# A change to a kernel

A Trainium2 kernel in Tile. Each change is traced through the code before it is run; then its result is given, and at the end why.

## The inputs

From the reference program:

~~~python
D_MODEL = 1024
BATCH = 1
SEQ = 512
DEPTH = 1
CHUNK = 64
Q_BLOCK = 128
N_MEM = 256
EPS = 1e-6
GLA_HEADS = 4
GLA_DK = D_MODEL // 16
GLA_DV = D_MODEL // 8
GLA_LOWRANK = 16
GLA_TAU = 16.0
FOX_HEADS = 8
FOX_DH = D_MODEL // 16
MEM_HEADS = 4
MEM_DH = D_MODEL // 8
D_FF = 4 * D_MODEL
N_BRANCH = 3
GLA_K = GLA_HEADS * GLA_DK
GLA_V = GLA_HEADS * GLA_DV
FOX_W = FOX_HEADS * FOX_DH
MEM_W = MEM_HEADS * MEM_DH
PROJ_SIZES = (GLA_K, GLA_K, GLA_V, GLA_V, GLA_LOWRANK, FOX_W, FOX_W, FOX_W, FOX_HEADS, MEM_W, N_BRANCH * D_MODEL)
D_IN = 2 * GLA_K + 2 * GLA_V + GLA_LOWRANK + 3 * FOX_W + FOX_HEADS + MEM_W + N_BRANCH * D_MODEL
kernel_name = "hybrid_gla_fox_memory_gated_block"
_drawn_inputs = setup_inputs
def setup_inputs(seed: int = 0) -> dict:
    key = jax.random.key(seed)
    ks = jax.random.split(key, 20)
    f32 = jnp.float32
    def nrm(k, shape, fan_in):
        return jax.random.normal(k, shape, f32) * (fan_in ** -0.5)
    def gain(k, shape):
        return 1.0 + 0.02 * jax.random.normal(k, shape, f32)
    L = DEPTH
    return {
        "x": jax.random.normal(ks[0], (BATCH, SEQ, D_MODEL), f32),
        "mem": jax.random.normal(ks[1], (BATCH, N_MEM, D_MODEL), f32),
        "g_mix": gain(ks[2], (L, D_MODEL)),
        "w_in": nrm(ks[3], (L, D_MODEL, D_IN), D_MODEL),
        "w_alpha_up": nrm(ks[4], (L, GLA_LOWRANK, GLA_K), GLA_LOWRANK),
        "b_alpha": 0.02 * jax.random.normal(ks[5], (L, GLA_K), f32),
        "b_forget": jax.random.uniform(ks[6], (L, FOX_HEADS), f32, 1.0, 5.0),
        "g_gla_head": gain(ks[7], (L, GLA_HEADS, GLA_DV)),
        "g_mem": gain(ks[8], (L, D_MODEL)),
        "w_mem_kv": nrm(ks[9], (L, D_MODEL, 2 * MEM_W), D_MODEL),
        "w_gla_o": nrm(ks[10], (L, GLA_V, D_MODEL), GLA_V),
        "w_fox_o": nrm(ks[11], (L, FOX_W, D_MODEL), FOX_W),
        "w_mem_o": nrm(ks[12], (L, MEM_W, D_MODEL), MEM_W),
        "w_out": nrm(ks[13], (L, D_MODEL, D_MODEL), D_MODEL),
        "g_ffn": gain(ks[14], (L, D_MODEL)),
        "w_ff1": nrm(ks[15], (L, D_MODEL, D_FF), D_MODEL),
        "w_ff2": nrm(ks[16], (L, D_FF, D_MODEL), D_FF),
        "g_final": gain(ks[17], (D_MODEL,)),
    }
def setup_inputs(seed=0):
    import zlib
    import numpy as np
    out = dict(_drawn_inputs(seed))
    spreads = {}
    factors = {'g_mix': 3.76,
     'b_alpha': 8.0,
     'g_gla_head': 23.076,
     'g_mem': 8.0,
     'g_ffn': 11.998,
     'g_final': 8.231}
    for name, (base, spread) in spreads.items():
        noise = np.random.default_rng([zlib.crc32(name.encode()), seed]).standard_normal(out[name].shape)
        drawn = base * np.exp(spread * noise) if base else spread * noise
        out[name] = __import__('jax').numpy.asarray(drawn.astype(out[name].dtype))
    for name, factor in factors.items():
        out[name] = (out[name] * factor).astype(out[name].dtype)
    return out
~~~

## The kernel

This version passes the check below. Parts that the changes do not touch are left out, as marked.

~~~python
from contextlib import ExitStack
from functools import partial
from itertools import chain, islice
import concourse.bass as bass
import concourse.tile as tile
from concourse import mybir
from concourse._compat import with_exitstack
F32 = mybir.dt.float32
F32R = mybir.dt.float32r
U8 = mybir.dt.uint8
BF16 = mybir.dt.bfloat16
AF = mybir.ActivationFunctionType
ALU = mybir.AluOpType
AX = mybir.AxisListType
P = 128
D = 1024
S = 512
M = 256
KT = D // P
NT = S // P
NF = 32
EPS = 1e-6
NEG = -1e30
LINE = 128
OFF = {"gq": 0, "gk": 256, "gv": 512, "gg": 1024, "ga": 1536, "fq": 1552, "fk": 2064,
       "fv": 2576, "ff": 3088, "mq": 3096, "gate_gla": 3608, "gate_fox": 4632, "gate_mem": 5656}
def chunk_list():
# ... lines 28 to 37 left out
    L += [("N", "w_in", 2 * j, OFF["gv"]) for j in range(4)]
    for n, c in (("gg", 4), ("mq", 4)):
        L += [("T", "w_in", OFF[n] + P * j) for j in range(c)]
    for g, o in (("gate_fox", "w_fox_o"), ("gate_mem", "w_mem_o"), ("gate_gla", "w_gla_o")):
        for j in range(KT):
            L.append(("T", "w_in", OFF[g] + P * j))
            if j % 2 == 0:
                L.append(("O", o, j // 2))
# ... lines 46 to 52 left out
def hybrid_block(ctx, tc, chunks, wst, xT, memT, xN, cols, gffn, gfin, wup, cst, out):
    nc = tc.nc
    PSUM = bass.MemoryType.PSUM
    index = {c: i for i, c in enumerate(chunks)}
    uid = [0]
    def nm(s):
        uid[0] += 1
        return f"{s}_{uid[0]}"
    cp = ctx.enter_context(tc.tile_pool(name="const", bufs=1))
    wp = ctx.enter_context(tc.tile_pool(name="weights", bufs=3))
    pmm = ctx.enter_context(tc.tile_pool(name="pmm", bufs=4, space=PSUM))
    pa = ctx.enter_context(tc.tile_pool(name="pa", bufs=4, space=PSUM))
    dram = ctx.enter_context(tc.tile_pool(name="dram", bufs=1, space=bass.MemoryType.DRAM))
    def pool(name, side=None, bufs=1):
        return tc.tile_pool(name=name, bufs=bufs, side=side, reuse_waits="tile")
    def mmt(shape=None):
        return pmm.tile(shape or [P, 512], F32, tag="mm", name=nm("mm"))
    def at_(shape=None):
# ... lines 71 to 83 stand in the diff
    tsum = {(n, q): dram.tile([2, P, 1024], F32, name=f"T{n}_{q}") for q in range(1, 4) for n in (1, 2, 3, 4)}
    def sum_ops():
        for q in range(1, 4):
            for n, src, add in ((1, "11", 0), (3, "12", 0), (1, "12", 1), (3, "22", 1), (2, 1, 0), (2, "22", 1), (4, 2, 0),
                                (4, "21", 1)):
                i = index["F", q, 0, src] if isinstance(src, str) else None
                yield tsum[n, q], tsum[src, q] if i is None else wst[i:i + 2], add
    sums = sum_ops()
    chunk_n = [0]
    def next_sum(after):
        chunk_n[0] += 1
        op = next(sums, None) if chunk_n[0] > 8 and chunk_n[0] % 2 else None
        if op is not None:
            to, src, add_ = op
            if add_:
                d = nc.gpsimd.dma_start(to, src, accum_op=ALU.add, max_dma_last_dim=8192)
            else:
                d = nc.gpsimd.dma_start(to, src)
# ... lines 102 to 108 left out
    def split_w(raw):
        hi = wp.tile([P, 1024], F32R, tag="hi", name=nm("whi"))
        lo = wp.tile([P, 1024], F32R, tag="lo", name=nm("wlo"))
        cast = nc.scalar.copy(hi, raw)
        nc.vector.tensor_tensor(lo, raw, f(hi), op=ALU.subtract)
# ... lines 114 to 118 left out
        nc.tensor.matmul(ps, lh, rh, start=start, stop=False)
        nc.tensor.matmul(ps, lh, rl, start=False, stop=False)
        nc.tensor.matmul(ps, ll, rh, start=False, stop=stop)
    def gT(key, rhi, rlo, evac, n=S):
        hi, lo = (t.rearrange("p (k c) -> p k c", k=KT) for t in (get_w(key) if isinstance(key[0], str) else key))
        ps = mmt()
# ... lines 125 to 129 left out
    def gN(keys, lhs, nt, mk, evac, tail=1, get=None):
        pss = [mk() for _ in range(nt)]
        n = len(keys)
        steps = [[j] for j in range(n - tail)] + [list(range(n - tail, n))]
        for js in steps:
            ws = {j: [t.rearrange("p (k c) -> p k c", k=2) for t in (get or get_w)(keys[j])] for j in js}
            for t in range(nt):
                for j in js:
                    for kk in range(2):
                        k = 2 * j + kk
                        a, b = lhs(k, slice(t * P, (t + 1) * P))
                        mm3(pss[t], a, b, ws[j][0][:, kk, :], ws[j][1][:, kk, :], k == 0, k == 2 * n - 1)
                        if k == 2 * n - 1:
                            evac(t, pss[t])
                        yield
    def run(*gens):
# ... lines 146 to 159 stand in the diff
    def split(hi, lo, src):
        nc.scalar.copy(hi, src)
        return nc.vector.tensor_tensor(lo, src, f(hi), op=ALU.subtract).ins
    def sq_cols(pool_, src, n, k, accs, pool_ks, tag):
        e = 1 if k in pool_ks else 0
        eng = nc.gpsimd if e else nc.vector
        if accs[e] is None:
            accs[e] = pool_.tile([P, n], F32, tag=f"{tag}_acc{e}", name=nm("acc"))
            nc.scalar.activation(accs[e], src[:, k, :], AF.Square)
        else:
            sq = pool_.tile([P, n], F32, tag=f"{tag}_sq{e}", name=nm("sq"), bufs=2)
            nc.scalar.activation(sq, src[:, k, :], AF.Square)
            eng.tensor_tensor(accs[e], accs[e], sq, op=ALU.add)
    def rms_cols(pool_, accs, n):
        accs = [a for a in accs if a is not None]
        ps = at_()
        for t in range(n // P):
            for i, a in enumerate(accs):
                nc.tensor.matmul(ps[:, t:t + 1], a[:, t * P:(t + 1) * P], ones[:, 0:1], start=i == 0, stop=i == len(accs) - 1)
        return rsqrt(pool_, ps[:, :n // P], 1.0 / D, n // P)
    def rsqrt(pool_, ss, inv, n):
        ms = pool_.tile([P, n], F32, tag="ms", name=nm("ms"), bufs=2)
        r = pool_.tile([P, n], F32, tag="rr", name=nm("rr"), bufs=2)
        nc.vector.tensor_scalar(ms, ss, inv, EPS, op0=ALU.mult, op1=ALU.add)
        nc.gpsimd.tensor_tensor(r, ms, mhalf[:, :n], op=ALU.pow)
        return r
    def bcast_rows(pool_, r, n, rb):
        ps = at_()
        for t in range(n // P):
            dg = pool_.tile([P, P], F32, tag="dg", name=nm("dg"), bufs=2)
            nc.scalar.mul(dg, ident, r[:, t:t + 1])
            nc.tensor.matmul(ps[:, t * P:(t + 1) * P], ones, dg, start=True, stop=True)
        nc.scalar.copy(rb, ps[:, :n])
# ... lines 193 to 196 left out
    uhi = up.tile([P, KT, S], F32R, tag="uhi", name="uhi")
    ulo = up.tile([P, KT, S], F32R, tag="ulo", name="ulo")
# ... lines 199 to 202 left out
    gkT = [gp.tile([P, S], F32, name=f"gkT{j}") for j in range(2)]
    gqT = [gp.tile([P, S], F32, name=f"gqT{j}") for j in range(2)]
    gv = gp.tile([P, NT, 512], F32, name="gv")
    sg = [gp.tile([P, S], F32, name=f"sg{j}") for j in range(4)]
    ofh = [ofp.tile([P, S], F32R, name=f"ofh{j}") for j in range(4)]
    ofl = [ofp.tile([P, S], F32R, name=f"ofl{j}") for j in range(4)]
# ... lines 209 to 212 left out
    with pool("front") as fp:
        rmb = gv[:, 0, 0:M]
        rxb = fp.tile([P, S], F32, name="rxb")
        memr = fp.tile([P, KT, M], F32, name="memr")
        xr = fp.tile([P, KT, S], F32, name="xr")
        pre = {}
        def lead(key, n, i):
            if key not in pre:
                late = index[key] > 2
                pre[key] = [(fp if late else wp).tile([P, 1024], F32, tag="lead" if late else "raw", name=nm("raw"),
                                                      bufs=2 if late else 3)]
                pre[key] += [wp.tile([P, 1024], F32R, tag=g, name=nm(g)) for g in ("hi", "lo")]
            sl = slice(i * 1024 // n, (i + 1) * 1024 // n)
            raw, hi, lo = (t[:, sl] for t in pre[key])
            nc.sync.dma_start(raw, wst[index[key]][:, sl])
            nc.scalar.copy(hi, raw)
            nc.vector.tensor_tensor(lo, raw, f(hi), op=ALU.subtract)
# ... lines 230 to 235 left out
        ps = at_()
        for _ in range(12):
            nc.tensor.matmul(ps, wz[:, :P], wz, start=True, stop=True)
        nc.scalar.activation(warm, warm, AF.Exp)
        nc.sync.dma_start(cols_s, cols)
        macc, xacc = [None, None], [None, None]
        for j in range(4):
            nc.sync.dma_start(memr[:, 2 * j:2 * j + 2], memT[:, 2 * j:2 * j + 2])
            for k in (2 * j, 2 * j + 1):
                nc.scalar.mul(mxh[:, k, :], memr[:, k, :], gmem[:, k:k + 1])
                nc.vector.scalar_tensor_tensor(mxl[:, k, :], memr[:, k, :], gmem[:, k:k + 1], f(mxh[:, k, :]),
                                               op0=ALU.mult, op1=ALU.subtract)
                if k == 2 * j:
# ... lines 249 to 262 stand in the diff
        get_plain = get_w
        def get_first(key):
            return pre[key][1:] if key in pre else get_plain(key)
        get_w = get_first
        UP = (2, 5)
        def mk_evac(h):
            raw = mk_raw(h)
            nc.vector.tensor_tensor(raw, raw, rmb, op=ALU.mult)
            split(mkh[:, h, :], mkl[:, h, :], raw)
        def mk_raw(h):
            return gkT[h // 2][:, (h % 2) * M:(h % 2) * M + M]
        def mk_proj(h):
            run(gT(("T", "w_mem_kv", P * h), mxh, mxl, lambda ps: nc.scalar.copy(mk_raw(h), ps[:, :M]), n=M))
            for k in (2 * h, 2 * h + 1):
                sq_cols(fp, xr, S, k, xacc, (1, 2, 3), "x")
                if k in UP:
                    nc.scalar.mul(xr[:, k, :], xr[:, k, :], gmix[:, k:k + 1])
        def mv_evac(t, ps):
            nc.scalar.mul(gqT[t], ps, rm[:, t:t + 1])
        mk_proj(0)
        mk_proj(1)
        rm = rms_cols(fp, macc, M)
# ... lines 285 to 291 stand in the diff
        rx = rms_cols(fp, xacc, S)
        for _ in range(5):
            next(mv)
        bcast_rows(fp, rx, S, rxb)
        for k in range(KT):
            ut = fp.tile([P, S], F32, tag="ut", name=nm("ut"), bufs=3)
            if k in UP:
                nc.gpsimd.tensor_tensor(ut, xr[:, k, :], rxb, op=ALU.mult)
            else:
                nc.vector.scalar_tensor_tensor(ut, xr[:, k, :], gmix[:, k:k + 1], rxb, op0=ALU.mult, op1=ALU.mult)
            u_end = split(uhi[:, k, :], ulo[:, k, :], ut)
        run(mv)
        get_w = get_plain
        def mem_split():
            for h in range(4):
                mk_evac(h)
            for t in range(2):
                split(mvh[:, t, :], mvl[:, t, :], gqT[t])
    with pool("fox") as xp:
        gaT = xp.tile([P, S], F32, tag="tt", name="gaT")
        def low_rank():
# ... lines 313 to 315 left out
            nc.scalar.copy(both, raw)
            low = slice(64, P)
            nc.vector.tensor_tensor(w3[:, :, low], raw3[:, :, low], f(w3[:, :, low]), op=ALU.subtract)
# ... lines 319 to 334 left out
        def decay_logs():
            for t in range(NT):
                z = at_()[:, :264]
# ... lines 338 to 343 left out
            nc.vector.tensor_tensor(lf, lf, ab[:, :, 256:], op=ALU.subtract)
            nc.vector.tensor_tensor(la, la, ab[:, :, :256], op=ALU.subtract)
        def decay_sums():
            ps = at_()
# ... lines 348 to 358 left out
        def decay_rows():
            psT = at_()
            nc.tensor.transpose(psT[:32, :P], Fc.rearrange("p t h -> p (t h)"), ident)
            nc.scalar.mul(nF, psT[:32, :P], -1.0)
            for t, (i, j) in enumerate(SLOTS):
                src = nF[8 * t:8 * t + 8, :]
                for b in (i, j):
                    if b is not None:
                        nc.scalar.dma_start(dF[:, b, :], src)
        V = xp.tile([P, NT, 8, 64], F32, name="V")
        PT = [xp.tile([P, 1280], F32, name=f"PT{e}") for e in range(2)]
        Pts = [[xp.tile([P, P * (i + 1)], F32, name=f"P{e}{i}") for i in range(NT)] for e in range(2)]
        QK = {}
        half = [slice(64 * e, 64 * e + 64) for e in range(2)]
        def fox_pair(j):
            Q, K = QK[j] = [[xp.tile([P, S], F32R, tag=f"{a}{b}", name=nm(a), bufs=2) for b in "hl"] for a in "QK"]
            def q_evac(ps):
                nc.scalar.mul(Q[0], ps, 0.125)
                nc.vector.scalar_tensor_tensor(Q[1], ps, 0.125, f(Q[0]), op0=ALU.mult, op1=ALU.subtract)
            yield from proj(OFF["fq"] + P * j, q_evac)
            yield from proj(OFF["fk"] + P * j, lambda ps: split(*K, ps))
        live = {}
        def fox_rows(j):
            live["F", j] = []
            for e in range(2):
                h = 2 * j + e
                F = xp.tile([P, 8, P], F32, tag="nFb", name=nm("nFb"), bufs=4)
                nc.scalar.dma_start(F[:, :7, :], dF[h:h + 1, :7, :].to_broadcast([P, 7, P]))
                diag = F[:, 2:8, :].rearrange("p (a b) c -> p a b c", a=2)[:, :, 0:2, :]
                m = cmask.rearrange("p (a b c) -> p a b c", a=1, b=1).to_broadcast([P, 2, 2, P])
                nc.gpsimd.tensor_tensor(diag, diag, m, op=ALU.add)
                live["F", j].append(F)
            live["s", j] = [[xp.tile([P, NT], F32, tag=f"{n}{e}", name=nm(n), bufs=2) for n in ("mx", "rs", "ri")]
                            for e in range(2)]
        def fox_scores(j, i):
            (qh, ql), (kh, kl) = QK[j]
            n = P * (i + 1)
            w = max(n, 256)
            sl = slice(i * P, (i + 1) * P)
            pss = [at_() for _ in range(2)]
            for a, (q, k) in enumerate(((qh, kh), (qh, kl), (ql, kh))):
                for e in range(2):
                    nc.tensor.matmul(pss[e][:, :w], q[half[e], sl], k[half[e], :w], start=a == 0, stop=a == 2)
            for e in range(2):
                F, Pt, ps = live["F", j][e], Pts[e][i], pss[e]
                mx, rs, ri = live["s", j][e]
                shape = "p (a b c) -> p a b c"
                if i == 3:
                    x, y, z = F.rearrange("p (a b) c -> p a b c", a=2)[:, :, 0:2, :],                         ps.rearrange(shape, a=2, b=2), Pt.rearrange(shape, a=2, b=2)
                elif i == 1:
                    x, y, z = F[:, 0:6, :].rearrange("p (a b) c -> p a b c", a=2)[:, :, 0, :],                         ps[:, :n].rearrange("p (a c) -> p a c", a=2), Pt.rearrange("p (a c) -> p a c", a=2)
                else:
                    x = F[:, 0:3, :] if i else F[:, 6:7, :]
                    x, y, z = x.rearrange("p a c -> p (a c)"), ps[:, :n], Pt
                nc.vector.tensor_tensor_reduce(out=z, in0=y, in1=x, scale=-1.0, scalar=3e38,
                                               op0=ALU.add, op1=ALU.min, accum_out=mx[:, i:i + 1])
                nc.scalar.activation(Pt, Pt, AF.Exp, bias=mx[:, i:i + 1], scale=-1.0, accum_out=rs[:, i:i + 1])
            for e in range(2):
# ... lines 417 to 435 stand in the diff
                for e in range(2):
                    nc.tensor.matmul(po[half[e], kt * P:], V[:, kt, 2 * j + e, :], PT[e][:, c0:c0 + S - kt * P],
                                     start=kt == 0, stop=kt == 3, skip_group_check=True)
            split(ofh[j], ofl[j], po)
        def v_evac(t, ps):
            nc.scalar.copy(V[:, t, :, :].rearrange("p h d -> p (h d)"), ps)
        def gla_q(j):
            return proj(OFF["gq"] + P * j, lambda ps: nc.scalar.mul(gqT[j], ps, 0.125))
        def gla_k(j):
            return proj(OFF["gk"] + P * j, lambda ps: nc.scalar.copy(gkT[j], ps))
        def gla_g(j):
            def evac(ps):
                tt = xp.tile([P, S], F32, tag="tt", name=nm("tt"))
                nc.scalar.activation(tt, ps, AF.Tanh, scale=0.5)
                nc.vector.scalar_tensor_tensor(sg[j], tt, 1.0, ps, op0=ALU.add, op1=ALU.mult)
                nc.vector.tensor_scalar(sg[j], sg[j], ghead[:, j:j + 1], 0.5, op0=ALU.mult, op1=ALU.mult)
# ... lines 452 to 454 left out
        pair = fox_pair(0)
        with tc.issue_after(u_end):
            next(pair)
            mem_split()
        run(pair)
        decay_logs()
        fv = v_chunks(OFF["fv"], v_evac)
        run(islice(fv, 14))
        decay_sums()
        run(islice(fv, 2))
        decay_rows()
# ... lines 466 to 486 stand in the diff
    edge.tile([P, 112], F32, name="edge_pad")
    mp = mst.enter_context(pool("merge", side="right"))
    acc = [mp.tile([P, S], F32, name=f"acc{j}") for j in range(KT)]
    ogp = mst.enter_context(pool("ogla", side="right"))
    ogh = [ogp.tile([P, S], F32R, name=f"ogh{j}") for j in range(4)]
    ogl = [ogp.tile([P, S], F32R, name=f"ogl{j}") for j in range(4)]
    omst = ExitStack()
    omp = omst.enter_context(pool("omem", side="right"))
    omh = [omp.tile([P, S], F32R, name=f"omh{j}") for j in range(4)]
    oml = [omp.tile([P, S], F32R, name=f"oml{j}") for j in range(4)]
    def branch(gate, wo, oh, ol, n, last=None):
        cur = {}
        def gate_evac(ps):
            cur["th"] = th = mp.tile([P, S], F32, tag="th", name=nm("th"))
            nc.scalar.activation(th, ps, AF.Tanh, scale=0.5)
        for j in range(KT):
            yield from gT(("T", "w_in", OFF[gate] + P * j), uhi, ulo, gate_evac)
            th = cur["th"]
            if j % 2 == 0:
                ow = [t.rearrange("p (j k c) -> p j k c", j=2, k=4) for t in get_w(("O", wo, j // 2))]
            py = mmt()
            for k in range(4):
                mm3(py, ow[0][:, j % 2, k, :], ow[1][:, j % 2, k, :], oh[k], ol[k], k == 0, k == 3)
                if k < 3:
                    yield
            if n == 0:
                nc.vector.scalar_tensor_tensor(acc[j], th, 1.0, py, op0=ALU.add, op1=ALU.mult)
            else:
                nc.vector.scalar_tensor_tensor(th, th, 1.0, py, op0=ALU.add, op1=ALU.mult)
                nc.gpsimd.tensor_tensor(acc[j], acc[j], th, op=ALU.add)
            if last is not None:
                h, l = last
                nc.scalar.mul(h[:, j, :], acc[j], 0.5)
                nc.vector.scalar_tensor_tensor(l[:, j, :], acc[j], 0.5, f(h[:, j, :]), op0=ALU.mult, op1=ALU.subtract)
            yield
    with pool("mematt") as ap:
        sc = float(P) ** -0.5
        st = {}
        def mem_q(h):
            def evac(ps):
                st["q", h] = [ap.tile([P, S], F32R, tag=g, name=nm(g), bufs=2) for g in ("qh", "ql")]
                split(*st["q", h], ps)
            return proj(OFF["mq"] + P * h, evac)
        def mem_scores(h):
            qh, ql = st["q", h]
            mx = ap.tile([P, NT], F32, tag="mx", name=nm("mx"), bufs=2)
            rs = ap.tile([P, NT], F32, tag="rs", name=nm("rs"), bufs=2)
            ri = ap.tile([P, NT], F32, tag="ri", name=nm("ri"), bufs=2)
            if h == 0:
                ap.tile([P, LINE - 48], F32, name="stat_pad")
            Pm = st["p", h] = ap.tile([P, NT, M], F32, tag="Pm", name=nm("Pm"), bufs=2)
            for g in range(2):
                ps = at_([P, 2, M])
                for i in range(2):
                    sl = slice((2 * g + i) * P, (2 * g + i + 1) * P)
                    mm3(ps[:, i, :], qh[:, sl], ql[:, sl], mkh[:, h, :], mkl[:, h, :], True, True)
                m2 = mx[:, 2 * g:2 * g + 2]
                nc.vector.tensor_reduce(m2, ps, axis=AX.X, op=ALU.max)
                nc.vector.tensor_scalar(m2, m2, -sc, None, op0=ALU.mult)
# ... lines 546 to 550 left out
            for t in range(NT):
                nc.vector.tensor_scalar(Pm[:, t, :], Pm[:, t, :], ri[:, t:t + 1], None, op0=ALU.mult)
        def mem_turn(h):
            Pm = st["p", h]
            ph, pl = st["t", h] = [ap.tile([P, 2, S], F32R, tag=g, name=nm(g), bufs=1) for g in ("ph", "pl")]
            for m in range(2):
                pt = at_()
                for t in range(NT):
                    nc.tensor.transpose(pt[:, t * P:(t + 1) * P], Pm[:, t, m * P:(m + 1) * P], ident)
                split(ph[:, m, :], pl[:, m, :], pt)
        def mem_values(h):
            ph, pl = st["t", h]
            po = at_()
            for m in range(2):
                sl = slice(h * P, (h + 1) * P)
                mm3(po, mvh[:, m, sl], mvl[:, m, sl], ph[:, m, :], pl[:, m, :], m == 0, m == 1)
            split(omh[h], oml[h], po)
        run(mem_q(0))
        steps = []
        for h in range(6):
# ... lines 571 to 619 stand in the diff
                    for e in range(2):
                        h = 2 * j + e
                        nc.tensor.matmul(pv[o][half[e], t, :], kdT[half[o], t, half[e]], gv[half[o], t, h * P:(h + 1) * P],
                                         start=True, stop=True)
            nc.vector.tensor_copy(prev[:, 1, :], pv[0][:, 0, :])
# ... lines 625 to 664 stand in the diff
            on = gs["o", h]
# ... lines 666 to 681 stand in the diff
    hN = [hp.tile([P, D], F32, name=f"h{t}") for t in range(NT)]
    hss = small(hp, 2 * NT, "hss").rearrange("p (t c) -> p t c", c=2)
    gf = hp.tile([P, D], F32, tag="gf", name="gf")
    nc.sync.dma_start(gf, gffn)
    def sumsq(sq, src, t, c, n):
        nc.scalar.activation(sq, src[:, 512 * c:512 * c + 512], AF.Square, accum_out=hss[:, t, n:n + 1])
        if n == 0:
            nc.vector.tensor_scalar(hss[:, t, 0:1], hss[:, t, 0:1], 1.0 / D, EPS, op0=ALU.mult, op1=ALU.add)
    def rms_tile(pool_, t):
        ms = pool_.tile([P, 1], F32, tag="ms", name=nm("ms"), bufs=2)
        r = pool_.tile([P, 1], F32, tag="rr", name=nm("rr"), bufs=2)
        nc.vector.tensor_scalar(ms, hss[:, t, 1:2], 1.0 / D, hss[:, t, 0:1], op0=ALU.mult, op1=ALU.add)
        nc.gpsimd.tensor_tensor(r, ms, mhalf[:, :1], op=ALU.pow)
        return r
    u2 = [up.tile([P, 4, 4, 256], F32R, tag=g, name=n) for g, n in (("uhi", "u2h"), ("ulo", "u2l"))]
    with pool("outp") as op_:
        mh = op_.tile([P, KT, S], F32R, name="mh")
        ml = op_.tile([P, KT, S], F32R, name="ml")
        for t in range(NT):
            nc.sync.dma_start(hN[t], xN[t * P:(t + 1) * P, :])
        run(branch("gate_gla", "w_gla_o", ogh, ogl, 2, last=(mh, ml)))
# ... lines 703 to 706 left out
        def res_evac(c):
            def go(t, ps):
                cs = slice(512 * c, 512 * c + 512)
                nc.vector.tensor_tensor(hN[t][:, cs], hN[t][:, cs], ps, op=ALU.add)
                sumsq(op_.tile([P, 512], F32, tag="hsq", name=nm("hsq"), bufs=2), hN[t], t, c, c)
                if c == 1:
                    r = rms_tile(op_, t)
                    un[t] = op_.tile([P, D], F32, tag="un", name=nm("un"), bufs=2)
                    for g in range(2):
                        gs_ = slice(512 * g, 512 * g + 512)
                        nc.vector.scalar_tensor_tensor(un[t][:, gs_], hN[t][:, gs_], r, gf[:, gs_], op0=ALU.mult, op1=ALU.mult)
            return go
        un = {}
        def own_w(key):
            hi, lo = (op_.tile([P, 1024], F32R, tag=g, name=nm(g), bufs=4) for g in ("fhi", "flo"))
# ... lines 722 to 725 left out
        run(gN([("N", "w_out", 2 * j, 0) for j in range(4)], of(mh, ml), NT, at_, res_evac(0)))
        c1 = gN([("N", "w_out", 2 * j, 512) for j in range(4)], of(mh, ml), NT, mmt, res_evac(1), tail=4, get=out_w)
        run(islice(c1, 24))
        ws = [[t.rearrange("p (k c) -> p k c", k=KT) for t in own_w(("T", "w_ff1", P * j))] for j in range(2)]
        def u2_turn(t):
            for g in range(2):
                pt = at_([P, 4, P])
                for k in range(4):
                    nc.tensor.transpose(pt[:, k, :], un[t][:, (4 * g + k) * P:(4 * g + k + 1) * P], ident)
                sl = slice(t % 2 * P, t % 2 * P + P)
                last = split(*(x[:, 2 * g + t // 2, :, sl] for x in u2), pt)
                nc.scalar.copy(plain[t // 2, g].rearrange("p (k t) -> p k t", k=4)[:, :, sl], pt)
            return last
        first = [mmt() for _ in ws]
        def half(j, i, ks=range(KT)):
            sl = slice(256 * i, 256 * i + 256)
            for k in ks:
                mm3(first[j][:, sl], ws[j][0][:, k, :], ws[j][1][:, k, :], *(x[:, 2 * (k // 4) + i, k % 4, :] for x in u2),
                    k == 0, k == KT - 1)
        u2_turn(0)
        run(islice(c1, 5))
        u2_turn(1)
        run(c1)
        u2_turn(2)
        half(0, 0)
        half(1, 0, range(4))
        norm_end = u2_turn(3)
        half(1, 0, range(4, KT))
        half(0, 1)
        half(1, 1)
    ORDER = (1, 2, 5, 6, 3, 7, 4)
    with pool("ff") as yp:
# ... lines 758 to 765 left out
            return yp.tile([P, S], F32, tag="sq", name=nm("sq"), bufs=2)
        def sub(to, x, y):
            nc.vector.tensor_tensor(to, x, y, op=ALU.subtract)
        def add(to, x, op=ALU.add):
# ... lines 770 to 790 left out
        def plain_evac(j, ps):
            i, a, to = j // 4, j % 4 // 2, od if j % 2 else ev
            sq = scratch()
# ... lines 794 to 799 left out
        def plain_tile(j):
# ... lines 801 to 808 left out
            to = ps.rearrange("p (h t) -> p h t", h=2)
# ... lines 810 to 813 left out
        def u2_sums():
# ... lines 815 to 818 left out
            for k in range(2):
                sl = slice(512 * k, 512 * k + 512)
# ... lines 821 to 928 left out
        def factor(q, n, i):
            if n in (2, 3):
                return ring(wst[index["B", q, i, {2: "21", 3: "22"}[n]]])
            to, x = {1: (b11, None), 5: (b11, "12"), 6: (b11, "22"), 7: (b12, "22"), 4: (b11, "21")}[n]
            if x is not None:
                send(to[i], wst[index["B", q, i, x]])
            return split_b(to[i])
        def second_product(q):
            for at, n in enumerate(ORDER):
                keep = n in (1, 5)
                if not keep:
                    ps = [mmt() for _ in range(2)]
                else:
                    ps = held.setdefault(n, [at_() for _ in range(2)] if q == 0 else None)
                end = q == NQ - 1 and n == ORDER[-1]
                for js in ([[0, 1]] if end else [[0], [1]]):
                    w = {i: [x.rearrange("p (k c) -> p k c", k=2) for x in factor(q, n, i)] for i in js}
                    for t in range(2):
                        for i in js:
                            for k in range(2):
                                sl = slice(256 * k + t * P, 256 * k + t * P + P)
                                mm3(ps[t], ch[i][:, LEFT[n], sl], cl[i][:, LEFT[n], sl], w[i][0][:, k, :], w[i][1][:, k, :],
                                    i == k == 0 and not (keep and q), i == k == 1 and (not keep or q == NQ - 1))
                        if js[-1] == 1 and not (keep and q < NQ - 1):
# ... lines 953 to 971 left out
        for q in range(1, NQ):
            first_product(q, 0)
            load_blocks(q)
            if q == NQ - 1:
                gl = hp.tile([P, D], F32, tag="gf", name="gl")
                nc.sync.dma_start(gl, gfin)
                for t in range(2):
                    add(C(1, 0, t), R7[t])
                    add(C(1, 1, t), R7[t], ALU.subtract)
            first_product(q, 1)
            second_product(q)
def layout(inputs):
    import numpy as np
    W = {n: np.asarray(inputs[n])[0] for n in ("w_in", "w_mem_kv", "w_gla_o", "w_fox_o", "w_mem_o", "w_out", "w_ff1", "w_ff2")}
    x = np.asarray(inputs["x"])[0]
    mem = np.asarray(inputs["mem"])[0]
    chunks = chunk_list()
    wst = np.zeros((len(chunks), P, 1024), np.float32)
    for i, c in enumerate(chunks):
# ... lines 991 to 994 left out
        elif c[0] == "B":
            _, q, h, (kh, ch) = c
            j = 8 * q + 4 * h + int(kh) - 1
            cs = slice(512 * (int(ch) - 1), 512 * int(ch))
            for n in range(2):
                wst[i, :, 512 * n:512 * n + 512] = W["w_ff2"][(j + 2 * n) * P:(j + 2 * n + 1) * P, cs]
        elif c[0] == "F":
            _, q, h, (kh, ch) = c
            ks = slice(512 * (int(kh) - 1), 512 * int(kh))
# ... lines 1004 to 1007 left out
        elif c[0] == "O":
            wst[i] = W[c[1]][:, 256 * c[2]:256 * c[2] + 256].reshape(4, P, 2, P).transpose(1, 2, 0, 3).reshape(P, -1)
        else:
            g = wst[i].reshape(P, KT, P)
            g[:, :, 0:16] = W["w_in"][:, OFF["ga"]:OFF["ga"] + 16].reshape(KT, P, 16).transpose(1, 0, 2)
            g[:, :, 32:40] = W["w_in"][:, OFF["ff"]:OFF["ff"] + 8].reshape(KT, P, 8).transpose(1, 0, 2)
# ... lines 1014 to 1020 stand in the diff
    cols[48, 20] = 1.0
    wup = np.zeros((P, 264), np.float32)
    for o in (0, 64):
        wup[o:o + 16, 0:256] = np.asarray(inputs["w_alpha_up"])[0]
        wup[o + 32:o + 40, 256:264] = np.eye(8, dtype=np.float32)
    wup[48, 0:256] = np.asarray(inputs["b_alpha"])[0]
    wup[48, 256:264] = np.asarray(inputs["b_forget"])[0]
# ... lines 1028 to 1042 stand in the diff
        "gfin": np.ascontiguousarray(np.broadcast_to(np.asarray(inputs["g_final"]), (P, D))),
        "wup": wup, "cst": cst,
    }
    return chunks, arrays
def build(chunks, arrays):
    import concourse.bacc as bacc
    nc = bacc.Bacc("TRN2", target_bir_lowering=False, num_devices=1)
    args = [nc.dram_tensor(f"in_{n}_dram", a.shape, mybir.dt.from_np(a.dtype), kind="ExternalInput").ap()
            for n, a in arrays.items()]
    out = nc.dram_tensor("out_0_dram", (S, D), F32, kind="ExternalOutput").ap()
# ... lines 1053 to 1056 left out
def kernel(**inputs):
# ... lines 1058 to 1061 left out
    return r.results[0]["out_0_dram"].reshape(1, S, D)
~~~

## The check

Each version is built for the chip and then run in the instruction-level simulator with its race detector on. The run must end, and the outputs must be finite and agree with the reference within bounds. A version can fail by a data race, a semaphore race, a deadlock, NaN or inf, wrong values, a read of memory that it has not written, or a refusal by the build. The simulator fills memory that was never written with NaN and refuses most reads of bytes that still belong to an earlier tile. Tile gives a tile its slot at its first write; tiles of one tag take their slots in the order in which the code first writes them, while other ready work may be reordered; a deadlock over slots is found when the kernel is built. The race detector takes semaphore waits and drains, with what follows from them, as order. Queue order serves between TensorE's matmuls and transposes, except in the row-tile case below; on another engine it does not order a compute instruction's write after an earlier compute instruction's read, whatever the distance. It also counts as data races, when nothing orders them, two engines on one PSUM bank and 32-partition quadrant, reads included; two matmuls from different row tiles of one tiling mode into one bank and quadrant; and two Pool instructions in which different Q7 cores both read or both write the same 16 partitions, the cores being counted from each operand's start partition. A wait on an engine's compute instruction covers its earlier compute instructions. Most reads of SBUF or PSUM bytes last written under another tensor's name are refused, padding included.

## Change 1, to the kernel above

~~~diff
--- before.py
+++ after.py
@@ -71,13 +71,13 @@
         return pa.tile(shape or [P, 512], F32, tag="a", name=nm("a"))
     def f(ap):
         return ap.bitcast(F32)
-    cst_s = cp.tile([P, 7 * P + 8], F32, name="cst_s")
-    cols_s = cp.tile([P, 24], F32, name="cols_s")
-    msk_s = cp.tile([P, 2, P], U8, name="msk_s")
+    cst_s = cp.tile([P, 6 * P], F32, name="cst_s")
+    cols_s = cp.tile([P, 32], F32, name="cols_s")
+    msk_s = cp.tile([P, 256], U8, name="msk_s")[:, :64]
     wup_s = cp.tile([P, 264], F32, name="wup_s")
     ident, ones, tri, tri64 = (cst_s[:, i * P:(i + 1) * P] for i in range(4))
-    cmask = cst_s[:, 6 * P:7 * P]
-    mhalf = cst_s[:, 7 * P:7 * P + 8]
+    cmask = cst_s[:, 4 * P:5 * P]
+    mhalf = cst_s[:, 5 * P + 64:6 * P]
     gmix, gmem, ghead, ones_row = cols_s[:, 0:8], cols_s[:, 8:16], cols_s[:, 16:20], cols_s[:, 20:21]
     def small(pool_, n, tag, name=None, bufs=1):
         return pool_.tile([P, LINE], F32, tag=tag, name=name or nm(tag), bufs=bufs)[:, :n]
@@ -146,14 +146,12 @@
         for g in gens:
             for _ in g:
                 pass
-    def weave(steps, units, *gens):
+    def weave(steps, *gens):
         fill = chain(*gens)
-        done = 0
-        for i, st in enumerate(steps):
-            st()
-            due = units * (i + 1) // len(steps)
-            while done < due and next(fill, fill) is not fill:
-                done += 1
+        for units, *fns in steps:
+            for st in fns:
+                st()
+            run(islice(fill, units))
         run(fill)
     def of(hi, lo):
         return lambda k, sl: (hi[:, k, sl], lo[:, k, sl])
@@ -249,14 +247,14 @@
                     lead(chunks[0], 4, j)
         lead(chunks[1], 1, 0)
         nc.sync.dma_start(cst_s[:, :2 * P], cst[:, :2 * P])
-        nc.sync.dma_start(cst_s[:, 7 * P:], cst[:, 7 * P:])
+        nc.sync.dma_start(cst_s[:, 5 * P:], cst[:, 5 * P:])
         lead(chunks[2], 1, 0)
         for j in range(4):
             nc.sync.dma_start(xr[:, 2 * j:2 * j + 2], xT[:, 2 * j:2 * j + 2])
             if j == 1:
                 lead(chunks[3], 1, 0)
         lead(chunks[4], 1, 0)
-        nc.sync.dma_start(cst_s[:, 2 * P:7 * P], cst[:, 2 * P:7 * P])
+        nc.sync.dma_start(cst_s[:, 2 * P:5 * P], cst[:, 2 * P:5 * P])
         nc.sync.dma_start(wup_s, wup)
         for k in range(KT):
             sq_cols(fp, memr, M, k, macc, range(KT), "m")
@@ -285,7 +283,7 @@
         mk_proj(2)
         bcast_rows(fp, rm, M, rmb)
         mk_proj(3)
-        nc.vector.tensor_copy(msk_s.rearrange("p a b -> p (a b)"), cst_s[:, 4 * P:6 * P])
+        nc.vector.tensor_copy(msk_s, cst_s[:, 5 * P:5 * P + 64])
         mv = gN([("N", "w_mem_kv", 2 * j, 512) for j in range(4)], of(mxh, mxl), 2, mmt, mv_evac)
         for _ in range(2):
             next(mv)
@@ -417,19 +415,22 @@
                 mx, rs, ri = live["s", j][e]
                 nc.vector.reciprocal(ri[:, i:i + 1], rs[:, i:i + 1])
                 nc.vector.tensor_scalar(Pts[e][i], Pts[e][i], ri[:, i:i + 1], None, op0=ALU.mult)
-        def fox_turn(e):
-            Ps, pt = Pts[e], PT[e]
-            b0, b1, b2 = at_(), at_(), at_()
-            for i in range(NT):
-                nc.tensor.transpose(b0[:, i * P:(i + 1) * P], Ps[i][:, 0:P], ident)
-            nc.scalar.copy(pt[:, 0:512], b0)
-            for i in range(1, NT):
-                nc.tensor.transpose(b1[:, (i - 1) * P:i * P], Ps[i][:, P:2 * P], ident)
-            nc.tensor.transpose(b1[:, 3 * P:], Ps[3][:, 3 * P:], ident)
-            nc.vector.tensor_copy(pt[:, 512:1024], b1)
-            for i in range(2, NT):
-                nc.tensor.transpose(b2[:, (i - 2) * P:(i - 1) * P], Ps[i][:, 2 * P:3 * P], ident)
-            nc.scalar.copy(pt[:, 1024:1280], b2[:, :256])
+        def fox_turn():
+            for e in range(2):
+                Ps, pt = Pts[e], PT[e]
+                b0, b1 = at_(), at_()
+                for i in range(NT):
+                    nc.tensor.transpose(b0[:, i * P:(i + 1) * P], Ps[i][:, 0:P], ident)
+                nc.scalar.copy(pt[:, 0:512], b0)
+                for i in range(1, NT):
+                    nc.tensor.transpose(b1[:, (i - 1) * P:i * P], Ps[i][:, P:2 * P], ident)
+                nc.tensor.transpose(b1[:, 3 * P:], Ps[3][:, 3 * P:], ident)
+                nc.vector.tensor_copy(pt[:, 512:1024], b1)
+            b2 = at_()
+            for e in range(2):
+                for i in range(2, NT):
+                    nc.tensor.transpose(b2[:, (2 * e + i - 2) * P:(2 * e + i - 1) * P], Pts[e][i][:, 2 * P:3 * P], ident)
+                nc.scalar.copy(PT[e][:, 1024:1280], b2[:, 256 * e:256 * e + 256])
         def fox_values(j):
             po = at_()
             for kt, c0 in enumerate((0, 512, 1024, 896)):
@@ -466,21 +467,20 @@
         run(fv)
         run(fox_pair(1))
         gvg = v_chunks(OFF["gv"], lambda t, ps: nc.scalar.copy(gv[:, t, :], ps))
-        def step(fn, *a):
-            if fn is fox_scores:
-                for i in a[1:]:
-                    fn(a[0], i)
-                if a[1] == 2 and a[0] < 3:
-                    fox_rows(a[0] + 1)
-            else:
-                fn(*a)
+        def scores(j, i):
+            fox_scores(j, i)
+            fox_scores(j, i + 1)
+            if i and j < 3:
+                fox_rows(j + 1)
+        fox_rows(0)
         steps = []
-        for j in range(5):
-            for fn, *a in ((fox_turn, 0), (fox_turn, 1), (fox_scores, j, 0, 1), (fox_scores, j, 2, 3), (fox_values, j - 1)):
-                if (j < 4) if fn is fox_scores else (j > 0):
-                    steps.append(partial(step, fn, *a))
-        fox_rows(0)
-        weave(steps, 128, gla_k(0), gla_k(1), gla_q(0), gla_q(1), fox_pair(2), fox_pair(3), gvg,
+        for j in range(4):
+            if j:
+                steps.append((9, fox_turn))
+            steps.append((9, partial(scores, j, 0)))
+            steps.append((14, partial(scores, j, 2)) + ((partial(fox_values, j - 1),) if j else ()))
+        steps += [(9, fox_turn), (0, partial(fox_values, 3))]
+        weave(steps, gla_k(0), gla_k(1), gla_q(0), gla_q(1), fox_pair(2), fox_pair(3), gvg,
               *[gla_g(j) for j in range(4)])
     mst = ExitStack()
     edge = mst.enter_context(pool("edge", side="right"))
@@ -571,49 +571,40 @@
             for fn, i in ((mem_values, h - 2), (mem_turn, h - 1), (lambda i: run(mem_q(i)), h + 1), (mem_scores, h)):
                 if 0 <= i < 4:
                     steps.append(partial(fn, i))
-        weave(steps, 96, branch("gate_fox", "w_fox_o", ofh, ofl, 0))
+        weave([(6, st) for st in steps], branch("gate_fox", "w_fox_o", ofh, ofl, 0))
     kvst.close()
     ofst.close()
     with pool("gla") as lp:
         NC = 8
-        qpos, qneg = (lp.tile([P, S], F32, name=n) for n in ("qpos", "qneg"))
-        kdT = lp.tile([P, NT, P], F32, name="kdT")
         half = [slice(64 * e, 64 * e + 64) for e in range(2)]
         gs = {}
         def decays(j):
             pb = at_()
             for t in range(NT):
                 nc.tensor.matmul(pb[:, t * P:(t + 1) * P], la[:, t, j * P:(j + 1) * P], tri64, start=True, stop=True)
-            ep = lp.tile([P, S], F32, tag="ep", name=nm("ep"))
-            en = lp.tile([P, S], F32, tag="en", name=nm("en"))
-            bl = small(lp, NC, "bl").rearrange("p (c o) -> p c o", o=1)
-            dec = small(lp, NC, "dec")
-            ek = lp.tile([P, NC, 64], F32, tag="ek", name=nm("ek"))
-            pb3 = pb.rearrange("p (c t) -> p c t", c=NC)
+            ep, en, ek, kn, kp = (lp.tile([P, S], F32, name=f"{n}{j}") for n in ("ep", "en", "ek", "kn", "kp"))
+            bl = small(lp, NC, f"bl{j}").rearrange("p (c o) -> p c o", o=1)
+            dec = small(lp, NC, f"dec{j}")
+            ek3, pb3 = (x.rearrange("p (c t) -> p c t", c=NC) for x in (ek, pb))
             nc.vector.tensor_copy(bl, pb3[:, :, 63:64])
-            nc.vector.tensor_tensor(ek, pb3, bl.to_broadcast([P, NC, 64]), op=ALU.subtract)
+            nc.vector.tensor_tensor(ek3, pb3, bl.to_broadcast([P, NC, 64]), op=ALU.subtract)
             nc.scalar.activation(ep, pb, AF.Exp)
             nc.scalar.activation(en, pb, AF.Exp, scale=-1.0)
             nc.scalar.activation(ek, ek, AF.Exp, scale=-1.0)
             nc.scalar.activation(dec, bl.rearrange("p c o -> p (c o)"), AF.Exp)
-            kn = lp.tile([P, S], F32, tag="kn", name=nm("kn"))
-            kp = lp.tile([P, S], F32, tag="kp", name=nm("kp"))
-            kd = lp.tile([P, S], F32, tag="kd", name=nm("kd"))
-            nc.vector.tensor_tensor(kd, gkT[j], ek.rearrange("p c t -> p (c t)"), op=ALU.mult)
-            nc.vector.tensor_tensor(kn, gkT[j], en, op=ALU.mult)
-            nc.vector.tensor_tensor(kp, gkT[j], ep, op=ALU.mult)
-            nc.vector.tensor_tensor(qpos, gqT[j], ep, op=ALU.mult)
-            nc.vector.tensor_tensor(qneg, gqT[j], en, op=ALU.mult)
-            gs["d", j] = dec, kn, kp, kd
+            for to, x, y in ((ek, gkT, ek), (kn, gkT, en), (kp, gkT, ep), (ep, gqT, ep), (en, gqT, en)):
+                nc.vector.tensor_tensor(to, x[j], y, op=ALU.mult)
+            gs["d", j] = dec, ek, ((kn, ep), (kp, en))
         def key_turn(j):
-            kd = gs["d", j][3]
+            kd = gs["d", j][1]
             pk = at_([P, NT, P])
             for t in range(NT):
                 nc.tensor.transpose(pk[:, t, :], kd[:, t * P:(t + 1) * P], ident)
-            nc.scalar.copy(kdT, pk)
+            gs["k", j] = lp.tile([P, NT, P], F32, name=f"kdT{j}")
+            nc.scalar.copy(gs["k", j], pk)
         def states(j):
-            dec = gs["d", j][0]
-            prev = gs["s", j] = lp.tile([P, NC, P], F32, tag="prev", name=nm("prev"))
+            dec, kdT = gs["d", j][0], gs["k", j]
+            prev = gs["s", j] = lp.tile([P, NC, P], F32, name=f"prev{j}")
             pv = [at_([P, 4, P]) for _ in range(2)]
             for t in range(NT):
                 for o in range(2):
@@ -625,40 +616,42 @@
             for c in range(1, NC - 1):
                 nc.vector.scalar_tensor_tensor(prev[:, c + 1, :], prev[:, c, :], dec[:, c:c + 1], pv[c % 2][:, c // 2, :],
                                                op0=ALU.mult, op1=ALU.add)
-        def gla_scores(j, m):
-            _, kn, kp, _ = gs["d", j]
-            kk, qq = ((kn, qpos), (kp, qneg))[m]
-            if m == 0:
-                gs["a", j] = [lp.tile([P, NT, P], F32, tag="at", name=nm("at"), bufs=2) for _ in range(2)]
-                for at in gs["a", j]:
-                    nc.gpsimd.memset(at, 0.0)
-            ps = [at_([P, NT, P]) for _ in range(2)]
+        def gla_scores(j):
+            at = gs["a", j] = lp.tile([P, 2, NT, 64], F32, name=f"at{j}")
+            for m, (kk, qq) in enumerate(gs["d", j][2]):
+                ps = at_([P, 2, NT, 64])
+                for t in range(NT):
+                    for o in range(2):
+                        sl = slice(t * P + 64 * o, t * P + 64 * o + 64)
+                        for e in range(2):
+                            nc.tensor.matmul(ps[half[o], e, t, :], kk[half[e], sl], qq[half[e], sl], start=True, stop=True)
+                if m == 0:
+                    nc.scalar.copy(at, ps)
+                else:
+                    nc.vector.copy_predicated(at.rearrange("p e t c -> p (e t) c"),
+                                              msk_s.rearrange("p (a c) -> p a c", a=1).to_broadcast([P, 2 * NT, 64]),
+                                              ps.rearrange("p e t c -> p (e t) c"))
+        def gla_values(j):
+            at, prev, qpos = gs["a", j], gs["s", j], gs["d", j][2][0][1]
+            pos = [at_([P, NT, P]) for _ in range(2)]
             for t in range(NT):
-                sl = slice(t * P, (t + 1) * P)
                 for e in range(2):
-                    nc.tensor.matmul(ps[e][:, t, :], kk[half[e], sl], qq[half[e], sl], start=True, stop=True)
-            for e in range(2):
-                nc.vector.copy_predicated(gs["a", j][e], msk_s[:, m:m + 1, :].to_broadcast([P, NT, P]), ps[e])
-        def gla_values(j):
-            ats, prev = gs["a", j], gs["s", j]
-            pos = [at_([P, NT, P]) for _ in range(2)]
-            for e in range(2):
-                h = 2 * j + e
-                for t in range(NT):
-                    nc.tensor.matmul(pos[e][:, t, :], ats[e][:, t, :], gv[:, t, h * P:(h + 1) * P], start=t == 0, stop=t == 0,
-                                     skip_group_check=True)
+                    h = 2 * j + e
+                    for o in range(2):
+                        nc.tensor.matmul(pos[e][half[o], t, :], at[half[o], e, t, :], gv[half[o], t, h * P:(h + 1) * P],
+                                         start=t == 0, stop=t == 0, skip_group_check=True)
             for c in range(1, NC):
                 for e in range(2):
                     nc.tensor.matmul(pos[e][half[c % 2], c // 2, :], qpos[half[e], 64 * c:64 * c + 64], prev[half[e], c, :],
                                      start=False, stop=True, skip_group_check=True)
             for e in range(2):
                 h, po = 2 * j + e, pos[e]
-                sq = lp.tile([P, NT, P], F32, tag="sq", name=nm("sq"))
+                sq = lp.tile([P, NT, P], F32, tag="sq", name=nm("sq"), bufs=2)
                 ss = lp.tile([P, NT], F32, tag="ss", name=nm("ss"), bufs=2)
                 nc.scalar.activation(sq, po, AF.Square)
                 nc.vector.tensor_reduce(ss, sq, axis=AX.X, op=ALU.add)
                 r = rsqrt(lp, ss, 1.0 / P, NT)
-                on = gs["o", h] = lp.tile([P, NT, P], F32, tag="on", name=nm("on"), bufs=2)
+                on = gs["o", h] = lp.tile([P, NT, P], F32, name=f"on{h}")
                 for t in range(NT):
                     nc.vector.tensor_scalar(on[:, t, :], po[:, t, :], r[:, t:t + 1], None, op0=ALU.mult)
         def gla_turn(h):
@@ -666,16 +659,14 @@
             pt = at_()
             for t in range(NT):
                 nc.tensor.transpose(pt[:, t * P:(t + 1) * P], on[:, t, :], ident)
-            og = lp.tile([P, S], F32, tag="og", name=nm("og"))
+            og = lp.tile([P, S], F32, tag="og", name=nm("og"), bufs=2)
             nc.vector.tensor_tensor(og, pt, sg[h], op=ALU.mult)
             split(ogh[h], ogl[h], og)
-        def idle(_):
-            pass
-        steps = [partial(fn, *i) for fn, *i in (
-            (decays, 0), (idle, 0), (idle, 0), (key_turn, 0), (gla_scores, 0, 0), (states, 0), (gla_scores, 0, 1), (idle, 0),
-            (gla_values, 0), (decays, 1), (gla_turn, 0), (gla_turn, 1), (key_turn, 1), (gla_scores, 1, 0), (states, 1),
-            (gla_scores, 1, 1), (idle, 0), (gla_values, 1), (gla_turn, 2), (gla_turn, 3))]
-        weave(steps, 96, branch("gate_mem", "w_mem_o", omh, oml, 1))
+        def call(units, fn, *js):
+            return (units, *(partial(fn, j) for j in js))
+        steps = [call(20, decays, 0, 1), call(0, key_turn, 0), call(8, gla_scores, 0), call(0, key_turn, 1), call(8, gla_scores, 1),
+                 call(16, states, 0, 1), call(22, gla_values, 0, 1), call(0, gla_turn, *range(4))]
+        weave(steps, branch("gate_mem", "w_mem_o", omh, oml, 1))
     gst.close()
     omst.close()
     hp = ctx.enter_context(pool("h"))
@@ -1014,7 +1005,7 @@
             g[:, :, 64:] = g[:, :, :64]
     def tl(a):
         return np.ascontiguousarray(a.T.reshape(KT, P, -1).transpose(1, 0, 2))
-    cols = np.zeros((P, 24), np.float32)
+    cols = np.zeros((P, 32), np.float32)
     cols[:, 0:8] = np.asarray(inputs["g_mix"])[0].reshape(KT, P).T
     cols[:, 8:16] = np.asarray(inputs["g_mem"])[0].reshape(KT, P).T
     cols[:, 16:20] = np.asarray(inputs["g_gla_head"])[0].T
@@ -1028,15 +1019,14 @@
     s = np.arange(P)[:, None]
     t = np.arange(P)[None, :]
     same = (s // 64) == (t // 64)
-    cst = np.zeros((P, 7 * P + 8), np.float32)
+    cst = np.zeros((P, 6 * P), np.float32)
     cst[:, 0:P] = np.eye(P)
     cst[:, P:2 * P] = 1.0
     cst[:, 2 * P:3 * P] = s <= t
     cst[:, 3 * P:4 * P] = np.where(same & (s <= t), 1.0 / 16.0, 0.0)
-    cst[:, 4 * P:5 * P] = same & (s <= t)
-    cst[:, 5 * P:6 * P] = same & (s > t)
-    cst[:, 6 * P:7 * P] = np.where(t > s, NEG, 0.0)
-    cst[:, 7 * P:7 * P + 8] = -0.5
+    cst[:, 4 * P:5 * P] = np.where(t > s, NEG, 0.0)
+    cst[:, 5 * P:5 * P + 64] = s % 64 > t[:, :64]
+    cst[:, 5 * P + 64:] = -0.5
     arrays = {
         "wst": wst, "xT": tl(x), "memT": tl(mem), "xN": np.ascontiguousarray(x), "cols": cols,
         "gffn": np.ascontiguousarray(np.broadcast_to(np.asarray(inputs["g_ffn"])[0], (P, D))),
~~~

### Trace

1. The hunks, in order.
- Constants: `cst_s` becomes 768 columns, `cols_s` 32, `msk_s` a 64-column view; `cmask` and `mhalf` move.
- `weave` takes a unit count per step.
- The two `cst` DMAs and the `msk_s` copy get new ranges.
- `fox_turn` handles both heads, with one shared PSUM tile `b2` (tag `a`).
- The fox and memory-attention step lists are rebuilt.
- `decays`, `key_turn`, `states`: tiles shared by both `j` become named tiles per `j`; three of the five products are written in place.
- `gla_scores`: one PSUM tile `ps` of shape `[P, 2, NT, 64]` per `m`, 64×64 matmuls, then a copy or `copy_predicated`.
- `gla_values`: matmuls split by `o` into `pos[e]`; `sq` and `og` get two buffers, `on` is named per head.
- New GLA step list; host `cols` and `cst` relaid.

2. Are all constants written before they are read? The DMAs cover columns 0:256, 640:768 and 256:640, which is all 768. Host side: `cmask` at 512:640, the mask at 640:704, -0.5 at 704:768. `mhalf = cst_s[:, 5 * P + 64:6 * P]` is 704:768, 64 wide, and `rsqrt` slices at most 4. `tensor_copy(msk_s, cst_s[:, 5 * P:5 * P + 64])` writes the 64 bytes that `copy_predicated` later reads. `cols` is 32 wide on both sides. The ranges agree.

3. Fox step order. For j=1 the order is `fox_turn`, `scores(1,0)`, `scores(1,2)`, `fox_values(0)`. `fox_turn` reads pair 0's `Pts` before `scores(1,0)` overwrites them. `fox_values(0)` reads `PT` before the next `fox_turn`. Units before `scores(2,0)`: 9+14, 9+9+14, 9, which is 64. The old list had 20 steps over 128 units, with `scores(2,0)` as step 9 and `128*9//20` = 57 units before it. Before `scores(3,0)` the new count is 64+9+14+9 = 96; the old was `128*14//20` = 89. So `QK[2]` and `QK[3]` are traced no later than before. The slot of `QK[2]` (bufs=2) frees after `scores(0,2)`, at unit 9; the yield count of `gT` is in lines left out.

4. Does the shared `b2` collide? For e=0 the transposes write columns 0:128 and 128:256, and `nc.scalar.copy(PT[e][:, 1024:1280], b2[:, 256 * e:256 * e + 256])` reads 0:256. For e=1 TensorE writes 256:512 of the same bank. These are two engines on one bank within one tile, a pair that Tile serializes with a wait. All transposes use 128 rows, so a single row tile writes. The values match the old `b2[:, :256]` per head.

5. Memory attention. The list holds 4 `mem_values`, 4 `mem_turn`, 3 `mem_q` and 4 `mem_scores`, 15 steps unless the omitted lines add one. At 6 units each that is 90 of 96, and `run(fill)` finishes the rest.

6. In-place products in `decays`. The order is `ek=gkT*ek`, `kn=gkT*en`, `kp=gkT*ep`, `ep=gqT*ep`, `en=gqT*en`. Both `kn` and `kp` read `en` and `ep` before these are overwritten. The pairs `(kn, ep)` and `(kp, en)` equal the old `(kn, qpos)` and `(kp, qneg)`. `gs["d", j][1]` is the old `kd`, and `gs["d", j][2][0][1]` is `qpos`. Each hazard is on one tile, so Tile places the waits.

7. `gla_scores`, the PSUM geometry. `ps = at_([P, 2, NT, 64])` holds 2·4·64 = 512 fp32 values, 2048 bytes per partition: one bank. The matmul is `nc.tensor.matmul(ps[half[o], e, t, :], kk[half[e], sl], qq[half[e], sl], start=True, stop=True)`. The operands start at partition 64e, the output at partition 64o.
- t=0, o=0, e=0: rows 0-63, output partitions 0-63, columns 0:64.
- t=0, o=0, e=1: rows 64-127, output partitions 0-63, columns 256:320.
- t=0, o=1: the same pair on output partitions 64-127.
- t=3, o=1, e=1: rows 64-127, partitions 64-127, columns 448:512.

The Trainium skill, in "TensorE: Matmul & The Clock Gate", takes the row of the tile position from where the operands start in SBUF. So e=0 and e=1 are row tiles 0 and 64 of one 64×64 mode, issued back to back into the same bank and the same two quadrants.

8. Does anything order that pair? Both are TensorE instructions writing disjoint columns. Tile gives two TensorE instructions queue order only, and the check does not accept queue order across row tiles. The removed line `ps = [at_([P, NT, P]) for _ in range(2)]` gave each `e` its own bank, and that separation goes with it. Nothing is traced between the two matmuls of the `e` loop. The Trainium skill, in "PSUM — Partial Sum Buffer", states that different row tiles cannot use one bank at the same time, that software must synchronise them, and that writes of 4 or more fp32 columns raise the collision error. These write 64 columns. The conflict is present on every schedule, from the second matmul of `gla_scores(0)`.

9. Values in `gla_scores`, apart from that. Every matmul has `start=True` and nothing accumulates, so cleared bits lose no data. The 16 matmuls fill all 128 partitions by 512 columns. `nc.scalar.copy(at, ps)` writes all of `at`, which replaces the removed `memset`. The mask `s % 64 > t[:, :64]` picks the m=1 result where key exceeds query, as the old second mask did.

10. `gla_values`. In `pos[e][half[o], t, :]`, row tile o writes output partitions 64o, so o=0 uses quadrants 0-1 and o=1 quadrants 2-3. `start=t == 0` clears the bits once per half; t=1..3 overwrite where bits are clear. The state matmuls then use row tile e into `pos[e][half[c % 2], c // 2, :]`. For e=0, c=1, row tile 0 writes partitions 64-127 of `pos[0]`, columns 0:128. Row tile 1 (o=1) wrote those quadrants of that bank earlier, now in the same 64-row mode; the old first matmuls used 128 rows. This is a second candidate of the same kind, met after step 8.

11. PSUM slots, tag `a`, four banks. `states` 0 and 1 take four `pv` tiles, `gla_values` 0 and 1 four `pos` tiles. Each is released by VectorE or ScalarE readers that need no new `a` tile; `branch` uses tag `mm`. No cycle forms.

12. SBUF in pool `gla`, in KiB per partition. Old: ten 2 KiB tiles (`qpos`, `qneg`, `kdT`, `ep`, `en`, `ek`, `kn`, `kp`, `kd`, `sq`) 20, `prev` 4, `at` 4, `on` 4, `og` 2, `bl` and `dec` 1: about 35. New: five tiles twice 20, `kdT` 4, `prev` 8, `at` 4, `sq` 4, `on` 8, `og` 4, `bl` and `dec` 2: about 54. The growth is 19 KiB. Several resident pools are in omitted lines, so the total cannot be formed; `kvst` and `ofst` close just before.

13. Weighing. A refusal for space would come first, but it is only possible. The row-tile pair of steps 7 and 8 is certain once the build succeeds, and precedes the candidate of step 10. The forecast is a data race on the `ps` bank in the first `gla_scores(0)` matmuls.

Verdict before the run: it fails with a data race (chance of passing: 4 in 100).

### Result

The version failed with a data race.

~~~text
PsumBankConflict: PSUM bank conflict (core 0): PE WRITE(a_432_2865) and the earlier PE WRITE(a_432_2865) both use PSUM bank 5, partitions 0-31, and nothing orders them: the earlier instruction is PE instruction #1552 and engine PE is only synchronized with PE instructions through #1487. PSUM collision: two Tensor Engine matmuls from different row tiles (stationary operands at SBUF partitions 0 and 64, tiling mode 64x64) write the same PSUM bank quadrant (partitions 0-63 and 0-63) without ordering. The PE array runs different row tiles of one tiling mode concurrently; on trn2 this is NRT error 1004 (PSUM_COLLISION) at 4 or more fp32 columns per matmul and silently wrong sums at 1-2 columns.
Prior Instruction I-2866 :  PE Matmult wait:S[DVE_49]>=304 out=[dt.float32@a_432_2865_set:[[512, 64], [1, 64]]] in=[dt.float32@ep0_2728_set:[[512, 64], [1, 64]], dt.float32@kn0_2731_set:[[512, 64], [1, 64]]] start_tensor_calc=True stop_tensor_calc=True tile_size=(64, 64) tile_position=(0, 0) 
Current Instruction I-2867 :  PE Matmult out=[dt.float32@a_432_2865_set+256:[[512, 64], [1, 64]]] in=[dt.float32@ep0_2728_set+32768:[[512, 64], [1, 64]], dt.float32@kn0_2731_set+32768:[[512, 64], [1, 64]]] start_tensor_calc=True stop_tensor_calc=True tile_size=(64, 64) tile_position=(64, 0) 
~~~

## Trying a fix

Steps 7 and 8 found this fault: I-2866 and I-2867 are the `e` pair in `gla_scores(0)`, stationary partitions 0 and 64, both writing partitions 0-63 of `a_432_2865`, bank 5. Step 10's pair in `gla_values` needs the same cure: each row tile needs its own bank.

~~~diff
--- before.py
+++ after.py
@@ -620,39 +620,43 @@
             at = gs["a", j] = lp.tile([P, 2, NT, 64], F32, name=f"at{j}")
             for m, (kk, qq) in enumerate(gs["d", j][2]):
-                ps = at_([P, 2, NT, 64])
+                ps = [at_([P, NT, 64]) for _ in range(2)]
                 for t in range(NT):
                     for o in range(2):
                         sl = slice(t * P + 64 * o, t * P + 64 * o + 64)
                         for e in range(2):
-                            nc.tensor.matmul(ps[half[o], e, t, :], kk[half[e], sl], qq[half[e], sl], start=True, stop=True)
-                if m == 0:
-                    nc.scalar.copy(at, ps)
-                else:
-                    nc.vector.copy_predicated(at.rearrange("p e t c -> p (e t) c"),
-                                              msk_s.rearrange("p (a c) -> p a c", a=1).to_broadcast([P, 2 * NT, 64]),
-                                              ps.rearrange("p e t c -> p (e t) c"))
+                            nc.tensor.matmul(ps[e][half[o], t, :], kk[half[e], sl], qq[half[e], sl], start=True, stop=True)
+                for e in range(2):
+                    if m == 0:
+                        nc.scalar.copy(at[:, e, :, :], ps[e])
+                    else:
+                        nc.vector.copy_predicated(at[:, e, :, :],
+                                                  msk_s.rearrange("p (a c) -> p a c", a=1).to_broadcast([P, NT, 64]), ps[e])
         def gla_values(j):
             at, prev, qpos = gs["a", j], gs["s", j], gs["d", j][2][0][1]
-            pos = [at_([P, NT, P]) for _ in range(2)]
+            own, far = ([at_([P, NT, P]) for _ in range(2)] for _ in range(2))
             for t in range(NT):
                 for e in range(2):
                     h = 2 * j + e
                     for o in range(2):
-                        nc.tensor.matmul(pos[e][half[o], t, :], at[half[o], e, t, :], gv[half[o], t, h * P:(h + 1) * P],
+                        po = own[e] if o == e else far[o]
+                        nc.tensor.matmul(po[half[o], t, :], at[half[o], e, t, :], gv[half[o], t, h * P:(h + 1) * P],
                                          start=t == 0, stop=t == 0, skip_group_check=True)
             for c in range(1, NC):
                 for e in range(2):
-                    nc.tensor.matmul(pos[e][half[c % 2], c // 2, :], qpos[half[e], 64 * c:64 * c + 64], prev[half[e], c, :],
-                                     start=False, stop=True, skip_group_check=True)
+                    nc.tensor.matmul(own[e][half[c % 2], c // 2, :], qpos[half[e], 64 * c:64 * c + 64], prev[half[e], c, :],
+                                     start=c == 1 + e, stop=True, skip_group_check=True)
             for e in range(2):
-                h, po = 2 * j + e, pos[e]
+                h, o = 2 * j + e, 1 - e
+                on = gs["o", h] = lp.tile([P, NT, P], F32, name=f"on{h}")
+                nc.scalar.copy(on[half[e], :, :], own[e][half[e], :, :])
+                nc.scalar.copy(on[half[o], :, :], far[o][half[o], :, :])
+                nc.vector.tensor_tensor(on[half[o], e:NT, :], on[half[o], e:NT, :], own[e][half[o], e:NT, :], op=ALU.add)
                 sq = lp.tile([P, NT, P], F32, tag="sq", name=nm("sq"), bufs=2)
                 ss = lp.tile([P, NT], F32, tag="ss", name=nm("ss"), bufs=2)
-                nc.scalar.activation(sq, po, AF.Square)
+                nc.scalar.activation(sq, on, AF.Square)
                 nc.vector.tensor_reduce(ss, sq, axis=AX.X, op=ALU.add)
                 r = rsqrt(lp, ss, 1.0 / P, NT)
-                on = gs["o", h] = lp.tile([P, NT, P], F32, name=f"on{h}")
                 for t in range(NT):
-                    nc.vector.tensor_scalar(on[:, t, :], po[:, t, :], r[:, t:t + 1], None, op0=ALU.mult)
+                    nc.vector.tensor_scalar(on[:, t, :], on[:, t, :], r[:, t:t + 1], None, op0=ALU.mult)
         def gla_turn(h):
             on = gs["o", h]
~~~

Every score bank now receives one row tile, and so do `own[e]` and `far[o]`. `own[1]` never writes partitions 0-63 at t=0; the sum skips them with `e:NT`. Values need four tag `a` banks, exactly its four buffers, released through copies and adds that need no further bank. `on` already exists, so SBUF does not grow. The start flag `c == 1 + e` and a fault hidden elsewhere in the large change are the remaining risks. Chance of passing: 82 in 100.

The patched version passed the check.

The run confirms that the patched version passes; it was not run on a chip. Giving each row tile its own bank cures the fault without making one row tile wait for the other. The cause's "each row tile needs its own bank" is too strict: a wait between the row tiles would also do. No run tested the `gla_values` hunks alone. Given up are the shared score bank and two spare tag `a` banks: one `gla_values` call takes all four.

## Why change 1 failed

Different row tiles of one tiling mode must not write one PSUM bank and quadrant unless software orders them: the message and the Trainium skill, "PSUM — Partial Sum Buffer", agree. Before the change, one score bank per `e` protected `gla_scores`; in `gla_values` the first matmuls used 128 rows, another tiling mode than the state matmuls. A chip would be harmed: at 64 columns that page gives error 1004.

The trace in hindsight. The forecast was right. Steps 7 and 8 decided it. How many units `gT` yields, which step 3 needs, rests on left-out lines, as do the 96 units of step 5 and the SBUF total of step 12. The run settles step 12's doubt: the build found space. Step 10's second candidate was not reached, and no run shows whether the check would report it; the patched version gives its row tiles separate banks and adds the parts in `on`.

To carry over. When a change merges PSUM tiles or shrinks matmuls to fewer than 128 rows, list for each bank and quadrant the tiling mode and the operands' start partitions of every matmul that writes it. Different row tiles of one tiling mode need separate banks, separate quadrants, or a wait or an explicit drain between them.
